# Two-layer trunk with recurrent, spatial-gating and attention branches and gated FFN

A Trainium2 kernel in Tile, and a series of changes to it. Each change is traced through the code, then its result is given.

Each layer projects normalised rows, runs a recurrent, a spatial-gating and an attention branch, merges them through gates, and ends with a feed-forward part in chunks of at most 512 columns; chunks 1 and 3 use `seven`, which forms a 2×2 block product from seven block products. Weights are staged by DMA and split by the scalar and vector engines into a high and a low float32r part, held in five single-slot ring tags each (`wh{i % RING}` and `wl{i % RING}`), and `products` issues three matmuls per term. Tags `b0` to `b3` (`acc_bank`) and `b4` to `b7` (`tp_bank(0)` to `tp_bank(3)`) each have one slot, one PSUM bank. `Flow` interleaves generator tasks with the matmul stream: every `atom_done` makes one `tick`, so yields count atoms. Semaphores follow from data dependencies, and a tile keeps its slot from its first write until all of its accesses are done.

## The inputs

The reference program's inputs, by name, type and shape:

~~~text
x: float32 [1, 256, 1024]
ln1_g: float32 [2, 1024]
w_in: float32 [2, 1024, 5632]
b_gate: float32 [2, 3072]
conv_w: float32 [2, 4, 256]
conv_b: float32 [2, 256]
lru_wa: float32 [2, 4, 64, 64]
lru_ba: float32 [2, 256]
lru_wi: float32 [2, 4, 64, 64]
lru_bi: float32 [2, 256]
lru_lambda: float32 [2, 256]
sg_ln_g: float32 [2, 256]
sg_ln_b: float32 [2, 256]
sg_w: float32 [2, 4, 128, 128]
sg_b: float32 [2, 4, 128]
q_norm_g: float32 [2, 64]
k_norm_g: float32 [2, 64]
lambda_q1: float32 [2, 64]
lambda_k1: float32 [2, 64]
lambda_q2: float32 [2, 64]
lambda_k2: float32 [2, 64]
subln_g: float32 [2, 128]
rel_bias: float32 [32, 4]
w_pa: float32 [2, 256, 1024]
w_pb: float32 [2, 256, 1024]
w_pc: float32 [2, 512, 1024]
w_o: float32 [2, 1024, 1024]
ln2_g: float32 [2, 1024]
w_ff_gate: float32 [2, 1024, 2816]
w_ff_up: float32 [2, 1024, 2816]
w_ff_down: float32 [2, 2816, 1024]
~~~

## The kernel

This version passes the check below. Parts that the changes do not touch are left out, as marked.

~~~python
import math
from contextlib import ExitStack
import numpy as np
import concourse.bass as bass
import concourse.tile as tile
from concourse import mybir
from concourse._compat import with_exitstack
from concourse.masks import make_identity
F32 = mybir.dt.float32
F32R = mybir.dt.float32r
AF = mybir.ActivationFunctionType
ALU = mybir.AluOpType
AX = mybir.AxisListType
PSUM = bass.MemoryType.PSUM
P = 128
D = 1024
S = 256
NR = S // P
DEPTH = 2
LRU = 256
SGW = 256
NG = 4
H = 4
DK = 64
DV = 128
FFN = 2816
CONV = 4
EPS = 1e-6
NBUCK = 32
MAXDIST = 2048
MASKED = -1e30
NW = 512
C_XG, C_UV, C_Q, C_K, C_V, C_GATE = 0, 1, 2, 3, 4, 5
NREL = S + P
STAGES = 6
AHEAD = 5
RING = 5
SEVEN = (1, 3)
LAST = 4
R_CONV, R_CB, R_BA, R_BI, R_LAM, R_SGB, R_QG, R_KG, R_SUB, R_END = (
    0, 16, 20, 24, 28, 32, 40, 42, 44, 46)
def bucket(rel):
    half = NBUCK // 2
    exact = half // 2
    n = abs(rel)
    if n >= exact:
        big = exact
        step = MAXDIST // exact
        while big < half - 1 and n ** (half - exact) * 1 >= (exact ** (half - exact)) * step ** (big + 1 - exact):
            big += 1
        n = big
    return n + (half if rel > 0 else 0)
def bucket_onehot():
    out = np.zeros((NBUCK, NREL), np.float32)
    for j in range(NREL - 1):
        out[bucket(j - (S - 1)), j] = 1.0
    return out
class Flow:
    def __init__(self):
        self.tasks = []
    def add(self, gen, wait=0):
        task = [wait, gen]
        self.tasks.append(task)
        return task
    def _advance(self, task):
        try:
            task[0] = next(task[1]) or 1
        except StopIteration:
            self.tasks.remove(task)
    def tick(self):
        for task in list(self.tasks):
            task[0] -= 1
            if task[0] <= 0:
                self._advance(task)
    def start(self, gen):
        self._advance(self.add(gen))
    def finish(self, *tasks):
        for task in tasks:
            while any(t is task for t in self.tasks):
                self._advance(task)
@with_exitstack
def trunk(ctx: ExitStack, tc: tile.TileContext, a: dict, onehot: bass.AP, out: bass.AP):
    nc = tc.nc
    def pool(name, bufs, **kw):
        return ctx.enter_context(tc.tile_pool(name=name, bufs=bufs, **kw))
# ... lines 86 to 96 left out
    def acc_bank():
        b = turn["acc"]
        turn["acc"] = (b + 1) % 4
        return psum.tile([P, NW], F32, tag=f"b{b}", name="acc")
    def tp_bank(b=None):
        if b is None:
            b = turn["tp"]
            turn["tp"] = (b + 1) % 4
        return psum.tile([P, NW], F32, tag=f"b{4 + b}", name="tp")
    def rows(w, k0, k, c0, c1):
        return w[k0 * P:(k0 + k) * P, c0:c1].rearrange("(k p) n -> p k n", p=P)
# ... lines 108 to 112 left out
    def unit(parts, slot=None):
        loads.append((slot, parts))
        return len(loads) - 1
    def plan(l):
        def cut(parts):
            cuts.append((unit(parts), []))
        def cols(w, c, n=4):
            for u in range(n):
                cut([(0, NW, rows(w, 2 * u, 2, c * NW, (c + 1) * NW))])
        def down_cut(k):
            cut([(0, D, wd[k * P:(k + 1) * P, :].unsqueeze(1))])
        def seven(c):
            def half(w, kh):
                return [rows(w, 4 * kh + 2 * u, 2, c * NW, (c + 1) * NW) for u in range(2)]
            b11, b21 = (half(a["w_ff_gate"][l], kh) for kh in range(2))
            b12, b22 = (half(a["w_ff_up"][l], kh) for kh in range(2))
            ks = iter(range(4 * c - 4, 4 * c))
            x = [unit([(0, NW, b11[u])], "merged") for u in range(2)]
            y = [unit([(0, NW, b12[u])], "qz") for u in range(2)]
            cuts.extend((x[u], [(x[u], b12[u]), (y[u], b22[u])]) for u in range(2))
            for u in range(2):
                cut([(0, NW, b21[u])])
            down_cut(next(ks))
            cuts.extend((x[u], [(x[u], b22[u])]) for u in range(2))
            down_cut(next(ks))
            down_cut(next(ks))
            cuts.extend((x[u], [(x[u], b21[u])]) for u in range(2))
            for u in range(2):
                cut([(0, NW, b22[u])])
            cuts.extend((y[u], []) for u in range(2))
            down_cut(next(ks))
            cuts.extend((x[u], []) for u in range(2))
# ... lines 145 to 147 left out
        for g in gates_order:
            if isinstance(g, tuple):
                cols(w_in, C_GATE + 2 * g[0] + g[1])
            else:
                n = int(g[-1])
                cols(a["w_pa"][l], n, 1)
# ... lines 154 to 157 left out
        for c in range(nfull + 1):
            if c in SEVEN:
                seven(c)
                continue
            if c < nfull:
                cols(a["w_ff_gate"][l], c)
                cols(a["w_ff_up"][l], c)
            else:
                lo, hi = c * NW, FFN
                for u in range(4):
# ... lines 168 to 180 left out
    def load():
        while state["loads"] < len(loads):
# ... lines 183 to 185 left out
            if slot is None:
# ... lines 187 to 190 left out
                state["out"] += 1
            else:
                tag = slot
                if sum(loads[j][0] == slot for j in staged) == 2:
                    return
            state["loads"] += 1
            if slot is None:
                st = ring.tile([P, 1024 // n, n], F32, tag=tag, name="st")
            else:
                st = work.tile([P, 1024 // n, n], F32, tag=tag, bufs=2, name="st")
            for lo, hi, src in parts:
                if i == 0:
                    for k in range(1024 // n):
                        nc.sync.dma_start(st[:, k:k + 1, lo:hi], src[:, k:k + 1, :])
                else:
                    state["load"] = nc.sync.dma_start(st[:, :, lo:hi], src).ins
            staged[i] = st
            if slot is None:
                return
    def make():
        for _ in making():
            pass
    def making():
# ... lines 214 to 218 left out
        wh = ring.tile(list(st.shape), F32R, tag=f"wh{i % RING}", name="wh")
        wl = ring.tile(list(st.shape), F32R, tag=f"wl{i % RING}", name="wl")
        made.append((wh, wl))
        for k in range(st.shape[1]) if i == 0 else (slice(None),):
            state["wh"] = nc.scalar.activation(wh[:, k], st[:, k], AF.Copy).ins
            state["wl"] = nc.vector.tensor_tensor(wl[:, k], st[:, k], wh[:, k].bitcast(F32), ALU.subtract).ins
# ... lines 225 to 231 left out
    def pump(most):
        if state["atom"] in (3, 4):
            with tc.issue_after(state["start"]):
                make()
            return
        free = sum(1 for t in freed if t <= state["atom"] - 2)
        while most and len(made) < len(cuts) and len(made) - free < RING:
            make()
            most -= 1
    def take():
        i = state["taken"]
        while len(made) <= i:
            make()
        state["taken"] += 1
        w = made[i]
        made[i] = None
        return w
    def release():
        freed.append(state["atom"])
    def atom_done():
        state["atom"] += 1
        pump(1)
        flow.tick()
    def products(acc, lhs, k, w, kk, cols, first, last, **kw):
        (ah, al), (wh, wl) = lhs, w
        nc.tensor.matmul(acc, ah[:, k, :], wh[:, kk, cols], start=first, stop=False, **kw)
        nc.tensor.matmul(acc, ah[:, k, :], wl[:, kk, cols], start=False, stop=False, **kw)
        state["pe"] = nc.tensor.matmul(acc, al[:, k, :], wh[:, kk, cols], start=False, stop=last, **kw).ins
    def project(sets, nunits, acc):
        for u in range(nunits):
            w = take()
            for r in range(NR):
                for kk in range(2):
                    k = 2 * u + kk
                    products(acc[r], sets[r][k // 4], k % 4, w, kk, slice(0, NW),
                             k == 0, k == 2 * nunits - 1)
                if r == NR - 1:
                    release()
                atom_done()
    def accs():
        return [acc_bank() for _ in range(NR)]
    def act_pair():
        ah = act.tile([P, 4, P], F32R, tag="ah", name="ah")
        al = act.tile([P, 4, P], F32R, tag="al", name="al")
        return ah, al
    def transpose(tp, src, k, at=0):
        for j in range(k):
            nc.tensor.transpose(tp[:, (at + j) * P:(at + j + 1) * P], src[:, j * P:(j + 1) * P], ident)
    def split(ps, k, scale=None):
        ah, al = act_pair()
        h_, l_ = (t[:, :k, :].rearrange("p k n -> p (k n)") for t in (ah, al))
        if scale is None:
            nc.scalar.activation(h_, ps[:, :k * P], AF.Copy)
            nc.vector.tensor_tensor(l_, ps[:, :k * P], h_.bitcast(F32), ALU.subtract)
        else:
            nc.scalar.activation(h_, ps[:, :k * P], AF.Copy, scale=scale)
            nc.vector.scalar_tensor_tensor(l_, ps[:, :k * P], scale, h_.bitcast(F32), ALU.mult, ALU.subtract)
        return ah, al
    def split_by_tile(ps, scales):
        ah, al = act_pair()
        for j in range(4):
            last = nc.scalar.activation(ah[:, j, :], ps[:, j * P:(j + 1) * P], AF.Copy, scale=scales[:, j:j + 1])
        for j in range(4):
            nc.vector.scalar_tensor_tensor(al[:, j, :], ps[:, j * P:(j + 1) * P], scales[:, j:j + 1],
                                           ah[:, j, :].bitcast(F32), ALU.mult, ALU.subtract)
        return (ah, al), last.ins
    def rsqrt_mean(out_, sums, n, width):
        nc.gpsimd.tensor_scalar(out_, sums, 1.0 / n, EPS, ALU.mult, ALU.add)
        nc.gpsimd.tensor_tensor(out_, out_, mhalf[:, :width], ALU.pow)
    class Norm:
        def __init__(self, i):
            self.gain = gain0 if i == 0 else gains[:, 8 * i:8 * i + 8]
            self.sq = [small.tile([P, 2], F32, tag=f"nsq{r}", name="nsq") for r in range(NR)]
            self.rstd = [small.tile([P, 1], F32, tag=f"rstd{r}", name="rstd") for r in range(NR)]
            self.sets = [[None, None] for _ in range(NR)]
        def operand(self, r, n):
            tp = tp_bank()
            transpose(tp, xs[r][:, n * NW:(n + 1) * NW], 4)
            self.sets[r][n], self.last = split_by_tile(tp, self.gain[:, 4 * n:4 * n + 4])
        def square(self, r, n):
            junk = work.tile([P, NW], mybir.dt.bfloat16, tag="junk", name="junk")
            nc.scalar.activation(junk, xs[r][:, n * NW:(n + 1) * NW], AF.Square,
                                 accum_out=self.sq[r][:, n:n + 1])
            if n == 1:
                t = small.tile([P, 1], F32, tag=f"nss{r}", name="nss")
                nc.gpsimd.tensor_tensor(t, self.sq[r][:, 0:1], self.sq[r][:, 1:2], ALU.add)
                rsqrt_mean(self.rstd[r], t, D, 1)
        def halves(self, n):
            for r in range(NR):
                self.operand(r, n)
                yield 1
            for r in range(NR):
                self.square(r, n)
                yield 1
    xs = [const.tile([P, D], F32, name=f"x{r}") for r in range(NR)]
    ident = const.tile([P, P], F32, name="ident")
    mhalf = const.tile([P, 8], F32, name="mhalf")
    grows = const.tile([2 * DEPTH * 8, P], F32, name="grows")
    gains = const.tile([P, 2 * DEPTH * 8], F32, name="gains")
    grow0 = const.tile([8, P], F32, name="grow0")
    gain0 = const.tile([P, 8], F32, name="gain0")
    vrows = const.tile([R_END, P], F32, name="vrows")
    lqk = const.tile([P, 4, DEPTH * DK], F32, name="lqk")
    relb = const.tile([NBUCK, H], F32, name="relb")
    oneh = const.tile([NBUCK, NREL], F32, name="oneh")
    vecs = const.tile([P, R_END], F32, name="vecs")
    c4 = const.tile([P, 4], F32, name="c4")
    cqz = const.tile([P, DEPTH, 2], F32, name="cqz")
    subv = const.tile([P, DEPTH], F32, name="subv")
    neglam = const.tile([P, DEPTH], F32, name="neglam")
    btile = const.tile([P, H, S], F32, name="btile")
    def lam_init(l):
        return 0.8 - 0.6 * math.exp(-0.3 * l)
    def load_x(r, n):
        nc.sync.dma_start(xs[r][:, n * NW:(n + 1) * NW], a["x"][0, r * P:(r + 1) * P, n * NW:(n + 1) * NW])
    def load_rows(some):
        for row, key, pat, kw in some:
            src = a[key].rearrange(pat, **kw) if pat else a[key]
            for c in range(P // src.shape[1]):
                nc.sync.dma_start(vrows[row:row + src.shape[0], c * src.shape[1]:(c + 1) * src.shape[1]], src)
# ... lines 352 to 362 left out
    def load_tables():
        nc.gpsimd.dma_start(relb, a["rel_bias"])
        nc.gpsimd.dma_start(oneh, onehot)
        for i, key in enumerate(("lambda_q1", "lambda_k1", "lambda_q2", "lambda_k2")):
            src = a[key].rearrange("(o l) d -> o (l d)", o=1)
            nc.gpsimd.dma_start(lqk[:, i, :], src.to_broadcast([P, DEPTH * DK]))
    def constants():
        tp = tp_bank()
        nc.tensor.transpose(tp[:, :R_END], vrows, ident[:R_END, :R_END])
        nc.vector.tensor_copy(vecs, tp[:, :R_END])
        sp = const.tile([P, 6, 4], F32, name="sp")
# ... lines 374 to 394 left out
        for l in range(DEPTH):
            nc.vector.tensor_scalar(subv[:, l:l + 1], vecs[:, R_SUB + l:R_SUB + l + 1],
                                    1.0 - lam_init(l), None, ALU.mult)
        tp = tp_bank()
        nc.tensor.matmul(tp[:H, :NREL], relb, oneh, start=True, stop=True)
        brow = const.tile([H, NREL], F32, name="brow")
        nc.vector.tensor_copy(brow, tp[:H, :NREL])
        row = dram.tile([1, H * NREL], F32, name="brow_dram")
        scr = dram.tile([P, H, NREL], F32, name="bscr")
# ... lines 404 to 415 left out
        dots = const.tile([P, 2, DEPTH], F32, name="dots")
# ... lines 417 to 426 left out
        ng = 2 * DEPTH * 8
        tp = tp_bank()
        nc.tensor.transpose(tp[:, :ng], grows, ident[:ng, :ng])
        nc.vector.tensor_copy(gains, tp[:, :ng])
    def layer_operands(l, dma):
        bd = lay.tile([P, 2, 2, P], F32, tag="bd", name="bd")
# ... lines 433 to 438 left out
        lngb = lay.tile([P, 2, SGW], F32, tag="lngb", name="lngb")
        for m, key in enumerate(("sg_ln_g", "sg_ln_b")):
            nc.sync.dma_start(lngb[:, m, :], a[key][l:l + 1, :].to_broadcast([P, SGW]))
        sgw = lay.tile([P, NG, P], F32, tag="sgw", name="sgw")
        dma.dma_start(sgw, a["sg_w"][l].rearrange("g t s -> t g s"))
        return bd, lngb, sgw
    def t2k(name):
        return work.tile([P, NW], F32, tag="t2k", bufs=8, name=name)
    def vec(row):
        return vecs[:, row:row + 1]
    def rglru(l, acc, rstd, bd, ysets):
        two = dict(t=2)
        xa_n = []
        for r in range(NR):
            t = work.tile([P, NW], F32, tag="nat", bufs=2, name="xan")
# ... lines 454 to 456 left out
        xaT = work.tile([P, 2, S + CONV - 1], F32, tag="xaT", name="xaT")
        gaT = t2k("gaT").rearrange("p (t s) -> p t s", **two)
        nc.gpsimd.memset(xaT[:, :, 0:CONV - 1], 0.0)
        for r in range(NR):
            tp = tp_bank()
            transpose(tp, xa_n[r], 4)
            tp3 = tp.rearrange("p (t s) -> p t s", t=4)
# ... lines 464 to 467 left out
        for t in range(2):
# ... lines 469 to 474 left out
            yield 1
        yield 14 if l == 0 else 2
        g_r, g_i, ga_, gw = (t2k(n).rearrange("p (t s) -> p t s", **two) for n in ("g_r", "g_i", "ga_", "gw"))
        for m, (dst, e, row) in enumerate(((g_r, ga_, R_BA), (g_i, gw, R_BI))):
            tp = tp_bank().rearrange("p (t s) -> p t s", **two)
            for t in range(2):
                nc.tensor.matmul(tp[:, t, :], bd[:, m, t, :], xc[:, t, :], start=True, stop=True)
# ... lines 482 to 522 left out
    def spatial(l, acc, rstd, lngb, sgw, ysets):
        u_n = work.tile([P, NR, SGW], F32, tag="u", name="u")
        v_n = work.tile([P, NR, SGW], F32, tag="vsg", name="vsg")
# ... lines 526 to 530 left out
        for r in range(NR):
            st = small.tile([P, 6], F32, tag="bnst", name="bnst")
            mv = small.tile([P, 2], F32, tag="bnmv", name="bnmv")
            rv = small.tile([P, 1], F32, tag="bnrv", name="bnrv")
# ... lines 535 to 539 left out
            rvs.append(rv)
        tp = tp_bank()
        for g in range(NG):
            nc.tensor.transpose(tp[:, g * P:(g + 1) * P], sgw[:, g, :], ident)
        wsT = lay.tile([P, NG, P], F32, tag="wsT", name="wsT")
# ... lines 545 to 554 left out
        yield 8
        tp = tp_bank().rearrange("p (r g c) -> p r g c", r=NR, g=NG)
        for g in range(NG):
            nc.tensor.matmul(tp[:, :, g, :], wsT[:, g, :], v_n[:, :, g * 64:(g + 1) * 64],
# ... lines 559 to 565 left out
        yield 4
        tp = tp_bank()
        for r in range(NR):
            transpose(tp, v_n[:, r, :], 2, at=2 * r)
# ... lines 570 to 575 left out
    def normed(acc, rstd, res):
        rrs = []
        for r in range(NR):
            sq = work.tile([P, NW], F32, tag="sq", bufs=2, name="sq")
            nc.scalar.activation(sq, acc[r], AF.Square, scale=rstd[r])
            ss = small.tile([P, 8], F32, tag="ss8", name="ss8")
            nc.vector.tensor_reduce(ss, sq.rearrange("p (g d) -> p g d", d=DK), AX.X, ALU.add)
            rr = small.tile([P, 8], F32, tag="rr8", name="rr8")
# ... lines 584 to 588 left out
        for r in range(NR):
            t = work.tile([P, NW], F32, tag="nat", bufs=2, name="qkn")
# ... lines 591 to 596 left out
    def queries(l, acc, rstd, qz):
        q_n = []
        yield from normed(acc, rstd, q_n)
        for r in range(NR):
            tp = tp_bank()
            transpose(tp, q_n[r], 4)
            qz[r] = work.tile([P, 2, H, P], F32, tag="qz", bufs=2, name="qz")
            for c in range(2):
                nc.scalar.activation(qz[r][:, c], tp.rearrange("p (h s) -> p h s", h=H), AF.Copy,
                                     scale=cqz[:, l, c:c + 1])
            yield 1
    def keys(acc, rstd, kT):
        k_n = []
        yield from normed(acc, rstd, k_n)
        for r in range(NR):
            tp = tp_bank()
            transpose(tp, k_n[r], 4)
            nc.vector.tensor_copy(kT[:, :, r * P:(r + 1) * P], tp.rearrange("p (h s) -> p h s", h=H))
            yield 1
    def attention(l, qz, kT, vv, ysets):
# ... lines 617 to 619 left out
        def scores(i):
            r, h = heads[i]
            nk = (r + 1) * P
            tp = tp_bank(1 + i % 2).rearrange("p (c k) -> p c k", c=2)
            st = work.tile([P, 2, S], F32, tag="s", bufs=3, name="s")
            nm = small.tile([P, 2], F32, tag="nm", bufs=3, name="nm")
            ss = small.tile([P, 2], F32, tag="ssum", bufs=3, name="ssum")
# ... lines 627 to 634 left out
        def differ(i):
            r, h = heads[i]
            nk = (r + 1) * P
            st, ss = live[i]
            if h == 0:
                rec[r] = small.tile([P, H, 2], F32, tag="rec", name="rec")
            nc.vector.reciprocal(rec[r][:, h, :], ss)
            nr = small.tile([P, 1], F32, tag="nratio", name="nratio")
            nc.vector.scalar_tensor_tensor(nr, rec[r][:, h, 1:2], neglam[:, l:l + 1], ss[:, 0:1],
                                           ALU.mult, ALU.mult)
            nc.vector.scalar_tensor_tensor(st[:, 0, :nk], st[:, 1, :nk], nr, st[:, 0, :nk], ALU.mult, ALU.add)
        def turned(i):
            r, h = heads[i]
            st, _ = live[i]
            ta = tp_bank(3)
            transpose(ta, st[:, 0, :], r + 1)
            at = work.tile([P, 2, P], F32, tag="at", bufs=2, name="at")
            nc.scalar.activation(at[:, :r + 1, :], ta[:, :(r + 1) * P].rearrange("p (j s) -> p j s", s=P), AF.Copy)
            live[i] = at
        def values(i):
            r, h = heads[i]
            if h == 0:
                o_ps[r] = tp_bank(0)
            at = live.pop(i)
            for j in range(r + 1):
                nc.tensor.matmul(o_ps[r][:, h * DV:(h + 1) * DV], at[:, j, :], vv[j][:, h * DV:(h + 1) * DV],
                                 start=(j == 0), stop=(j == r))
        def finish(r):
            o = work.tile([P, H, DV], F32, tag="o", bufs=2, name="o")
            nc.vector.tensor_tensor(o, o_ps[r].rearrange("p (h e) -> p h e", h=H),
                                    rec[r][:, :, 0:1].to_broadcast([P, H, DV]), ALU.mult)
            sq = work.tile([P, NW], F32, tag="sq", bufs=2, name="sqo")
            nc.scalar.activation(sq, o.rearrange("p h e -> p (h e)"), AF.Square)
            yield 1
            ss = small.tile([P, H], F32, tag="sso", name="sso")
            nc.vector.tensor_reduce(ss, sq.rearrange("p (h e) -> p h e", h=H), AX.X, ALU.add)
            ro = small.tile([P, H], F32, tag="ro", name="ro")
            rsqrt_mean(ro, ss, DV, H)
            yield 2
            nc.vector.tensor_tensor(o, o, ro.unsqueeze(2).to_broadcast([P, H, DV]), ALU.mult)
            yield 1
            tp = tp_bank(3)
            transpose(tp, o.rearrange("p h e -> p (h e)"), 4)
            ysets[r][1] = split(tp, 4, subv[:, l:l + 1])
        n = len(heads)
        for i in range(n + 4):
            if i >= 4 and heads[i - 4][1] == H - 1:
                flow.start(finish(heads[i - 4][0]))
            if 0 <= i - 3 < n:
                values(i - 3)
            if 0 <= i - 2 < n:
                turned(i - 2)
            if 0 <= i - 1 < n:
                differ(i - 1)
            if i < n:
                scores(i)
            yield 2
    def layer(l, norm1, operands):
        rstd = norm1.rstd
        bd, lngb, sgw = operands
        ysets = [[act_pair(), None] for _ in range(NR)]
        qz, vv = [None] * NR, []
        kT = work.tile([P, H, S], F32, tag="kT", name="kT")
        def win_chunk():
            acc = accs()
            project(norm1.sets, 4, acc)
            return acc
        def copy_v(acc):
            for r in range(NR):
                t = work.tile([P, NW], F32, tag="vv", bufs=2, name="vv")
                nc.scalar.activation(t, acc[r], AF.Copy, scale=rstd[r])
                vv.append(t)
            yield 1
        acc = win_chunk()
        ta = flow.add(rglru(l, acc, rstd, bd, ysets))
        if l == 0:
            flow.add(constants())
        acc = win_chunk()
        tb = flow.add(spatial(l, acc, rstd, lngb, sgw, ysets))
        acc = win_chunk()
        tq = flow.add(queries(l, acc, rstd, qz))
        acc = win_chunk()
        tk = flow.add(keys(acc, rstd, kT))
        acc = win_chunk()
        tv = flow.add(copy_v(acc))
        flow.tick()
        flow.finish(tv)
        flow.finish(ta, tb, tq, tk)
        flow.add(attention(l, qz, kT, vv, ysets))
        tg = {}
        merged = [None, None]
        def gate(b, n, bg, acc):
            for r in range(NR):
                t = t2k("tg")
                nc.vector.scalar_tensor_tensor(t, acc[r], rstd[r], bg, ALU.mult, ALU.add)
                nc.scalar.activation(t, t, AF.Tanh, scale=0.5)
                tg[b, n, r] = t
            yield 1
        def weigh(b, n, acc):
            for r in range(NR):
                g = tg.pop((b, n, r))
                m = merged[r][:, n * NW:(n + 1) * NW]
                nc.vector.scalar_tensor_tensor(g if b else m, g, 1.0, acc[r], ALU.add, ALU.mult)
                if b:
                    eng = nc.vector if n and b == 2 else nc.gpsimd
                    eng.tensor_tensor(m, m, g, ALU.add)
            yield 1
        msets = [[None, None] for _ in range(NR)]
        def merged_operand(n):
            for r in range(NR):
                tp = tp_bank()
                transpose(tp, merged[r][:, n * NW:(n + 1) * NW], 4)
                msets[r][n] = split(tp, 4)
                yield 1
        def merge(n):
            for b in range(3):
                acc = accs()
                k0 = (0, 2, 0)[b]
                nu = (1, 1, 2)[b]
                for u in range(nu):
                    w = take()
                    for r in range(NR):
                        for kk in range(2):
                            products(acc[r], ysets[r][b // 2], k0 + 2 * u + kk, w, kk, slice(0, NW),
                                     u == 0 and kk == 0, u == nu - 1 and kk == 1)
                        if r == NR - 1:
                            release()
                        atom_done()
                flow.add(weigh(b, n, acc))
                if n == 1 and b == 0:
                    flow.add(merged_operand(0), 1)
        bgs = {}
        def bias_load(g):
            bg = work.tile([P, NW], F32, tag="bg", bufs=2, name="bg")
            c0 = g[0] * D + g[1] * NW
            nc.gpsimd.dma_start(bg, a["b_gate"][l:l + 1, c0:c0 + NW].to_broadcast([P, NW]))
            bgs[g] = bg
        order = [g for g in gates_order if isinstance(g, tuple)]
        for r in range(NR):
            merged[r] = work.tile([P, D], F32, tag="merged", bufs=2, name="merged")
        bias_load(order[0])
        for g in gates_order:
            if isinstance(g, tuple):
                i = order.index(g)
                if i + 1 < len(order):
                    bias_load(order[i + 1])
                flow.add(gate(*g, bgs.pop(g), win_chunk()))
            else:
                flow.finish(*list(flow.tasks))
                merge(int(g[-1]))
        norm2 = Norm(2 * l + 1)
        def residual(n, acc):
            for r in range(NR):
                xh = xs[r][:, n * NW:(n + 1) * NW]
                nc.vector.scalar_tensor_tensor(xh, acc[r], 0.5, xh, ALU.mult, ALU.add)
            yield 1
            yield from norm2.halves(n)
        flow.tick()
        flow.add(merged_operand(1), 1)
        for n in range(2):
            acc = accs()
            project(msets, 4, acc)
            flow.add(residual(n, acc))
        nxt = Norm(2 * (l + 1)) if l + 1 < DEPTH else None
        rstd2 = norm2.rstd
        hsets = {}
        def hidden(c, sg, us, w, banks):
            for r in range(NR):
                nc.vector.scalar_tensor_tensor(sg[r][:, :w], us[r], rstd2[r], sg[r][:, :w], ALU.mult, ALU.mult)
            yield 1
            for r in range(NR):
                tp = tp_bank(banks[r])
                transpose(tp, sg[r], w // P)
                hsets[c, r] = split(tp, w // P)
                yield 1
        def silu(gs, w, sg):
            for r in range(NR):
                t = t2k("sg")
                nc.scalar.activation(t[:, :w], gs[r], AF.Silu, scale=rstd2[r])
                sg.append(t)
            yield 1
        s_ops = {}
        def block_sums():
            t = {}
            for r in range(NR):
                for n in range(2):
                    ah, al = norm2.sets[r][n]
                    t[r, n] = t2k("sum").rearrange("p (k n) -> p k n", n=P)
                    nc.gpsimd.tensor_tensor(t[r, n], ah.bitcast(F32), al.bitcast(F32), ALU.add)
                    yield 1
            for name, o, p, q, op in (("s1", (1, 1), (1, 0), (1, 1), ALU.subtract),
                                      ("s3", (1, 0), (0, 0), (1, 0), ALU.subtract),
                                      ("s2", (0, 0), (1, 1), (0, 0), ALU.subtract),
                                      ("s4", (0, 1), (0, 1), (0, 0), ALU.add)):
                nc.gpsimd.tensor_tensor(t[o], t[p], t[q], op)
                yield 1
                if name == "s1":
                    sh, sl = (work.tile([P, 4, P], F32R, tag="vv", bufs=2, name=n) for n in ("sh", "sl"))
                else:
                    sh, sl = (sums.tile([P, 4, P], F32R, tag=n, name=n) for n in ("sh", "sl"))
                nc.scalar.activation(sh, t[o], AF.Copy)
                nc.vector.tensor_tensor(sl, t[o], sh.bitcast(F32), ALU.subtract)
                s_ops[name] = sh, sl
                yield 1
        def block(bank, lhs, first):
            for u in range(2):
                w = take()
                for kk in range(2):
                    k = 2 * u + kk
                    products(bank, lhs, k, w, kk, slice(0, NW), first and k == 0, k == 3, skip_group_check=True)
                release()
                atom_done()
        def half_hidden(c, r, t, sg):
            nc.vector.scalar_tensor_tensor(sg, t, rstd2[r], sg, ALU.mult, ALU.mult)
            yield 1
            tp = tp_bank(3)
            transpose(tp, sg, 4)
            hsets[c, r] = split(tp, 4)
            yield 1
        def seven(c):
            (a11, a12), (_, a22) = norm2.sets
            ks = iter(range(4 * c - 4, 4 * c))
            x, w, z = tp_bank(2), tp_bank(0), tp_bank(1)
            def copy(bank):
                t = t2k("part")
                nc.scalar.activation(t, bank, AF.Copy)
                return t
            def gate0(t):
                nc.vector.tensor_tensor(t, t, w, ALU.add)
                nc.scalar.activation(t, t, AF.Silu, scale=rstd2[0])
                yield 1
            block(x, a11, True)
            g0 = copy(x)
            block(w, a12, True)
            flow.start(gate0(g0))
            down_units([next(ks)])
            block(z, s_ops["s1"], True)
            u1 = copy(z)
            down_units([next(ks)])
            down_units([next(ks)])
            block(x, s_ops["s2"], False)
            u0 = copy(x)
            block(z, s_ops["s4"], False)
            nc.vector.tensor_tensor(u0, z, u0, ALU.subtract)
            t0 = flow.add(half_hidden(c, 0, u0, g0), 1)
            block(x, s_ops["s3"], False)
            nc.vector.tensor_tensor(u1, u1, x, ALU.subtract)
            down_units([next(ks)])
            flow.finish(t0)
            block(x, a22, False)
            g1 = t2k("sg")
            nc.scalar.activation(g1, x, AF.Silu, scale=rstd2[1])
            return flow.add(half_hidden(c, 1, u1, g1), 1)
        def gate_up(c):
            sg = []
            if c < nfull:
                ga = accs() if c == 0 else [tp_bank(0), tp_bank(1)]
                project(norm2.sets, 4, ga)
                ts = flow.add(silu(ga, NW, sg))
                ua = accs() if c == 0 else [tp_bank(2), tp_bank(3)]
                project(norm2.sets, 4, ua)
                flow.finish(ts)
                return flow.add(hidden(c, sg, ua, NW, (0, 1) if c else (3, 3)))
            ga = [tp_bank(0), tp_bank(1)]
            project(norm2.sets, 4, ga)
            flow.finish(flow.add(silu([t[:, :rest] for t in ga], rest, sg)))
            return flow.add(hidden(c, sg, [t[:, rest:] for t in ga], rest, (2, 3)))
        downs = {}
        def down(k, w, r, n):
            products(downs[r, n], hsets[k // 4, r], k % 4, w, 0, slice(n * NW, (n + 1) * NW),
                     k == 0, k == nk_down - 1)
        def down_units(ks):
            if not downs:
                for n in range(2):
                    for r in range(NR):
                        downs[r, n] = acc_bank()
            for k in ks:
                w = take()
                for n in range(2):
                    for r in range(NR):
                        down(k, w, r, n)
                    if n == 1:
                        release()
                    atom_done()
        def last_units(ks):
            ws = [take() for k in ks]
            for n in range(2):
                if nxt is None:
                    for r in range(NR):
                        for k, w in zip(ks, ws):
                            down(k, w, r, n)
                        atom_done()
                        xh = xs[r][:, n * NW:(n + 1) * NW]
                        nc.vector.tensor_tensor(xh, xh, downs[r, n], ALU.add)
                        nc.sync.dma_start(out[0, r * P:(r + 1) * P, n * NW:(n + 1) * NW], xh)
                else:
                    for k, w in zip(ks, ws):
                        for r in range(NR):
                            down(k, w, r, n)
                        if n == 1:
                            release()
                        atom_done()
                    flow.add(added(n))
        def added(n):
            for r in range(NR):
                xh = xs[r][:, n * NW:(n + 1) * NW]
                nc.vector.tensor_tensor(xh, xh, downs[r, n], ALU.add)
            yield 1
            yield from nxt.halves(n)
        flow.add(block_sums(), 2)
        th = None
        for c in range(nfull + 1):
            if c in SEVEN:
                th = seven(c)
                continue
            if th is not None and c - 1 in SEVEN:
                before = th
                th = gate_up(c)
                flow.finish(before)
            else:
                th = gate_up(c)
            if 1 <= c < nfull:
                down_units(range(4 * c - 4, 4 * c))
                flow.finish(th)
        ks = list(range(4 * nfull - 4, nk_down))
        down_units(ks[:-LAST])
        flow.finish(th)
        if nxt is not None:
            ops = layer_operands(l + 1, nc.sync)
        last_units(ks[-LAST:])
        if nxt is None:
            return None
        return nxt, ops
    def gain_rows(i):
        return a["ln2_g" if i % 2 else "ln1_g"][i // 2].rearrange("(k p) -> k p", p=P)
    def first_halves():
        for r in range(NR):
            with tc.issue_after(state["pe"]):
                norm.operand(r, 1)
            state["start"] = norm.last
            yield 1
        with tc.issue_after(norm.last):
            for n in range(2):
                for r in range(NR):
                    norm.square(r, n)
        yield 1
    with tc.manual_schedule():
        load_x(0, 0)
        nc.sync.dma_start(grow0, gain_rows(0))
        load()
        load_x(1, 0)
        load()
        load_x(0, 1)
        load_x(1, 1)
        load()
        load()
        nc.gpsimd.memset(mhalf, -0.5)
        make_identity(nc, ident)
        nc.scalar.activation(mhalf[:, 0:1], mhalf[:, 0:1], AF.Copy)
        nc.gpsimd.memset(btile[0:64, :, S - 64:S], MASKED)
        tp = tp_bank()
        nc.tensor.transpose(tp[:, :8], grow0, ident[:8, :8])
        nc.vector.tensor_copy(gain0, tp[:, :8])
        load_rows(vectors[:6])
        norm = Norm(0)
        first = making()
        next(first)
        norm.operand(0, 0)
        list(first)
        norm.operand(1, 0)
        load_rows(vectors[6:])
        make()
    operands = layer_operands(0, nc.gpsimd)
    load_tables()
    for i in range(2 * DEPTH):
        nc.gpsimd.dma_start(grows[8 * i:8 * i + 8, :], gain_rows(i))
    flow.add(first_halves(), 1)
    res = norm, operands
    for l in range(DEPTH):
        res = layer(l, *res)
_INS = ["x", "ln1_g", "w_in", "b_gate", "conv_w", "conv_b", "lru_wa", "lru_ba", "lru_wi", "lru_bi",
        "lru_lambda", "sg_ln_g", "sg_ln_b", "sg_w", "sg_b", "q_norm_g", "k_norm_g", "lambda_q1",
        "lambda_k1", "lambda_q2", "lambda_k2", "subln_g", "rel_bias", "w_pa", "w_pb", "w_pc", "w_o",
        "ln2_g", "w_ff_gate", "w_ff_up", "w_ff_down"]
def kernel(**inputs):
    import concourse.bacc as bacc
    from concourse.bass_utils import run_bass_kernel_spmd
    nc = bacc.Bacc("TRN2", target_bir_lowering=False, num_devices=1)
    arrays, aps = {}, {}
    def given(name, arr):
        arrays[f"in_{name}_dram"] = arr
        return nc.dram_tensor(f"in_{name}_dram", arr.shape, mybir.dt.from_np(arr.dtype),
                              kind="ExternalInput").ap()
    for name in _INS:
        aps[name] = given(name, np.ascontiguousarray(inputs[name]))
    onehot = given("bucket_onehot", bucket_onehot())
    out = nc.dram_tensor("out_0_dram", (1, S, D), F32, kind="ExternalOutput").ap()
    with tile.TileContext(nc) as tc:
        trunk(tc, aps, onehot, out)
    r = run_bass_kernel_spmd(nc, [arrays], core_ids=[0])
    return r.results[0]["out_0_dram"]
~~~

## The check

Each version is built for the chip and then run in the instruction-level simulator with its race detector on. The run must end, and the outputs must be finite and agree with the reference within bounds. A version can fail by a data race (a PSUM bank conflict among them), a semaphore race, a deadlock, NaN or inf, wrong values, a read of memory that it has not written, or a refusal by the build. The simulator fills memory that was never written with NaN and refuses most reads of bytes that still belong to an earlier tile. Tile gives a tile its slot at its first write; tiles of one tag take their slots in the order in which the code first writes them, while other ready work may be reordered; a deadlock over slots is found when the kernel is built.

## Change 1, to the kernel above

~~~diff
--- before.py
+++ after.py
@@ -846,7 +846,7 @@
                 atom_done()
         def half_hidden(c, r, t, sg):
             nc.vector.scalar_tensor_tensor(sg, t, rstd2[r], sg, ALU.mult, ALU.mult)
-            yield 1
+            yield 3
             tp = tp_bank(3)
             transpose(tp, sg, 4)
             hsets[c, r] = split(tp, 4)
@@ -854,7 +854,7 @@
         def seven(c):
             (a11, a12), (_, a22) = norm2.sets
             ks = iter(range(4 * c - 4, 4 * c))
-            x, w, z = tp_bank(2), tp_bank(0), tp_bank(1)
+            x, w = tp_bank(0), tp_bank(1)
             def copy(bank):
                 t = t2k("part")
                 nc.scalar.activation(t, bank, AF.Copy)
@@ -868,6 +868,7 @@
             block(w, a12, True)
             flow.start(gate0(g0))
             down_units([next(ks)])
+            z = tp_bank(2)
             block(z, s_ops["s1"], True)
             u1 = copy(z)
             down_units([next(ks)])
@@ -880,7 +881,6 @@
             block(x, s_ops["s3"], False)
             nc.vector.tensor_tensor(u1, u1, x, ALU.subtract)
             down_units([next(ks)])
-            flow.finish(t0)
             block(x, a22, False)
             g1 = t2k("sg")
             nc.scalar.activation(g1, x, AF.Silu, scale=rstd2[1])
@@ -888,13 +888,14 @@
         def gate_up(c):
             sg = []
             if c < nfull:
-                ga = accs() if c == 0 else [tp_bank(0), tp_bank(1)]
+                first, second = ((1, 2), (0, 3)) if c - 1 in SEVEN else ((0, 1), (2, 3))
+                ga = accs() if c == 0 else [tp_bank(b) for b in first]
                 project(norm2.sets, 4, ga)
                 ts = flow.add(silu(ga, NW, sg))
-                ua = accs() if c == 0 else [tp_bank(2), tp_bank(3)]
+                ua = accs() if c == 0 else [tp_bank(b) for b in second]
                 project(norm2.sets, 4, ua)
                 flow.finish(ts)
-                return flow.add(hidden(c, sg, ua, NW, (0, 1) if c else (3, 3)))
+                return flow.add(hidden(c, sg, ua, NW, first if c else (3, 2)))
             ga = [tp_bank(0), tp_bank(1)]
             project(norm2.sets, 4, ga)
             flow.finish(flow.add(silu([t[:, :rest] for t in ga], rest, sg)))
~~~

The change moves `x`, `w` and `z` in `seven` to banks 0, 1 and 2, allocates `z` later, drops `flow.finish(t0)`, lengthens the yield in `half_hidden`, and reassigns banks in `gate_up`. Two things are to be checked: whether `hidden`'s bank-2 tile for `c == 0` is written and read before `z`'s first write, and whether `half_hidden`'s bank-3 transposes precede `ua`'s first write there.

`hidden` for `c == 0` is added with wait 0. The units of `block(x, a11, True)` give ticks 1 and 2, those of `block(w, a12, True)` ticks 3 and 4. Tick 1 scales, tick 2 transposes row 0 into bank 3, and tick 3 transposes row 1 into bank 2 and reads it in `split`. `down_units([next(ks)])` takes ticks 5 and 6, and only then does `block(z, s_ops["s1"], True)` write bank 2. So `z` waits only for accesses already issued.

The second `half_hidden` is added with wait 1 as `seven` returns. In `gate_up`, atom 1 scales, and `yield 3` puts the bank-3 transposes and `split` at atom 4. `ua`, with `second` equal to `(0, 3)`, is first written after the 8 atoms of `ga`. The first `half_hidden` used bank 3 on its own fourth tick, the last atom of `down_units`, so the dropped finish leaves nothing unset.

`ga` in banks 1 and 2 follows the last reads of `w` and `z`, and `ua[0]` follows the Silu that reads `x`. No tile waits for a later access.

Verdict: it passes the check.

Result: the version passed the check.

## Change 2, to the kernel above

~~~diff
--- before.py
+++ after.py
@@ -846,7 +846,7 @@
                 atom_done()
         def half_hidden(c, r, t, sg):
             nc.vector.scalar_tensor_tensor(sg, t, rstd2[r], sg, ALU.mult, ALU.mult)
-            yield 1
+            yield 3
             tp = tp_bank(3)
             transpose(tp, sg, 4)
             hsets[c, r] = split(tp, 4)
@@ -854,7 +854,7 @@
         def seven(c):
             (a11, a12), (_, a22) = norm2.sets
             ks = iter(range(4 * c - 4, 4 * c))
-            x, w, z = tp_bank(2), tp_bank(0), tp_bank(1)
+            x, w = tp_bank(0), tp_bank(1)
             def copy(bank):
                 t = t2k("part")
                 nc.scalar.activation(t, bank, AF.Copy)
@@ -868,6 +868,7 @@
             block(w, a12, True)
             flow.start(gate0(g0))
             down_units([next(ks)])
+            z = tp_bank(2)
             block(z, s_ops["s1"], True)
             u1 = copy(z)
             down_units([next(ks)])
@@ -876,11 +877,10 @@
             u0 = copy(x)
             block(z, s_ops["s4"], False)
             nc.vector.tensor_tensor(u0, z, u0, ALU.subtract)
-            t0 = flow.add(half_hidden(c, 0, u0, g0), 1)
+            flow.add(half_hidden(c, 0, u0, g0), 1)
             block(x, s_ops["s3"], False)
             nc.vector.tensor_tensor(u1, u1, x, ALU.subtract)
             down_units([next(ks)])
-            flow.finish(t0)
             block(x, a22, False)
             g1 = t2k("sg")
             nc.scalar.activation(g1, x, AF.Silu, scale=rstd2[1])
~~~

The change puts `x`, `w` and `z` of `seven` in banks 0, 1 and 2, allocates `z` later, removes `flow.finish(t0)`, and lengthens the yield in `half_hidden`. Two things are to be checked: whether both `half_hidden` tasks set their `hsets` entries before `down` reads them, and whether `gate_up`'s `ga` and `ua` first write banks 0 to 3 only after all accesses to earlier tiles there are issued.

The first `half_hidden` is added with wait 1 after `block(z, s_ops["s4"], False)`. Its ticks are two atoms of `block(x, s_ops["s3"], False)` and two of `down_units([next(ks)])`: the first scales, and after `yield 3` the fourth transposes, splits and sets `hsets[c, 0]`. The second task scales at atom 1 of the next `gate_up` and sets `hsets[c, 1]` at atom 4 of 16. `down` reads these entries for `k` from `4 * c` to `4 * c + 3`, in the `down_units` that follows `flow.finish(before)`. Both are set first.

In that `gate_up`, `ga` takes banks 0 and 1. `x` was last read by the Silu into `g1`, and `w` by `gate0`, both issued inside `seven`. `ua` takes banks 2 and 3 after 8 atoms. `z` was last read by `nc.vector.tensor_tensor(u0, z, u0, ALU.subtract)`, and the second task's bank-3 tile was read by `split` at atom 4.

Bank 2 is also free for `z` itself: `hidden` uses banks `(3, 3)` for `c == 0`, and before `c == 3` the call `flow.finish(th)` has issued the reads of `ua`. Every wait points backwards.

Verdict: it passes the check.

Result: the version passed the check.

## Change 3, on top of change 1

~~~diff
--- before.py
+++ after.py
@@ -846,7 +846,7 @@
                 atom_done()
         def half_hidden(c, r, t, sg):
             nc.vector.scalar_tensor_tensor(sg, t, rstd2[r], sg, ALU.mult, ALU.mult)
-            yield 3
+            yield 1
             tp = tp_bank(3)
             transpose(tp, sg, 4)
             hsets[c, r] = split(tp, 4)
@@ -877,7 +877,7 @@
             u0 = copy(x)
             block(z, s_ops["s4"], False)
             nc.vector.tensor_tensor(u0, z, u0, ALU.subtract)
-            t0 = flow.add(half_hidden(c, 0, u0, g0), 1)
+            flow.add(half_hidden(c, 0, u0, g0), 1)
             block(x, s_ops["s3"], False)
             nc.vector.tensor_tensor(u1, u1, x, ALU.subtract)
             down_units([next(ks)])
~~~

The change shortens the yield in `half_hidden` from 3 to 1 and no longer keeps the task of its first call in `t0`. Two things are to be checked: whether `half_hidden`'s transposes into bank 3, now issued earlier, follow all accesses to that bank's previous tile, and whether `hsets[c, 0]` is set before `down` reads it with no explicit finish on that task.

With `yield 1`, the first `half_hidden` scales at the first atom of `block(x, s_ops["s3"], False)` and transposes into bank 3 at the second. For `c == 1` the tile before it there is row 0 of `hidden`, placed by `(3, 2)`; it was transposed and split at tick 2 of `seven`, sixteen atoms earlier. For `c == 3` it is `ua[1]` of chunk 2, placed by `second` as `(0, 3)`; its reads in `hidden` were issued before `flow.finish(th)` returned. The second `half_hidden` transposes at atom 2 of `gate_up`, after the first one's `split`, and `ua` comes after atom 8. Each holder of the slot has had all its accesses issued.

`hsets[c, 0]` is set in the same advance as those transposes, and the first atom of the next `down_units` ends the task. `down` reads the entry from `k = 4 * c` on, in the `down_units` after `gate_up(c + 1)` and its 16 atoms. The version it starts from has no `flow.finish(t0)` either, so nothing else uses the name `t0`, and the entry is ready without a finish.

Verdict: it passes the check.

Result: the version passed the check.

## Change 4, on top of change 1

~~~diff
--- before.py
+++ after.py
@@ -846,7 +846,7 @@
                 atom_done()
         def half_hidden(c, r, t, sg):
             nc.vector.scalar_tensor_tensor(sg, t, rstd2[r], sg, ALU.mult, ALU.mult)
-            yield 3
+            yield 1
             tp = tp_bank(3)
             transpose(tp, sg, 4)
             hsets[c, r] = split(tp, 4)
@@ -854,7 +854,7 @@
         def seven(c):
             (a11, a12), (_, a22) = norm2.sets
             ks = iter(range(4 * c - 4, 4 * c))
-            x, w = tp_bank(0), tp_bank(1)
+            x, w, z = tp_bank(2), tp_bank(0), tp_bank(1)
             def copy(bank):
                 t = t2k("part")
                 nc.scalar.activation(t, bank, AF.Copy)
~~~

The change shortens the yield in `half_hidden` to 1 and assigns `x`, `w` and `z` banks 2, 0 and 1 at the top of `seven`, keeping the later `z = tp_bank(2)`. Two things are to be checked: whether `x` has had its last access before that later `z` is first written, and whether `hidden`'s bank-2 tile for `c == 0` can get its slot alongside `x`.

`x` is now `tp_bank(2)`, first written by `block(x, a11, True)`. When `block(z, s_ops["s1"], True)` reaches the later `z = tp_bank(2)`, `x` still has its `s2`, `s3` and `a22` blocks and the Silu ahead. `z` could not get the bank's one slot there, which is a fault in itself, but another tile stands between the two.

`hidden` for `c == 0` uses banks `(3, 2)`. Tick 1, after the first write of `x`, scales; tick 2 transposes row 0 into bank 3; tick 3, after the first unit of `w`, transposes row 1 into bank 2. The order in bank 2 is `x`, `hidden`, `z`, so `hidden` meets the block first.

Its `split` makes `hsets[0, 1]`, which the first `down_units` needs for `r = 1`. Counting the cuts of `plan`'s `seven` from 0, that unit holds cut 4, and with `RING = 5` cut 9 needs the same `wh` slot. Cut 9 feeds `block(x, s_ops["s2"], False)`. `hidden` waits for `x`, `x` for cut 9, cut 9 for `down`, and `down` for `hidden`. The build deadlocks.

Verdict: it deadlocks.

Result: the version deadlocked.

~~~text
DeadlockException: Deadlock detected!
Tile st_2575 (needed by I-2576, InstDMACopy from kernel.py::206) is waiting for a slot of tag 'qz' of pool 'work' (bufs=2); all of that tag's slots are held by st_1999, st_2001.
Tile bg_4276 (needed by I-4277, InstDMACopy from kernel.py::770) is waiting for a slot of tag 'bg' (without tag= or offset=, a tile's tag is its name) of pool 'work' (bufs=2); all of that tag's slots are held by bg_4135, bg_4137.
Tile st_2571 (needed by I-2572, InstDMACopy from kernel.py::206) is waiting for a slot of tag 'merged' of pool 'work' (bufs=2); all of that tag's slots are held by st_1995, st_1997.
Tile st_2365 (needed by I-2366, InstDMACopy from kernel.py::206) is waiting for a slot of tag 'st1' of pool 'ring' (bufs=1); all of that tag's slots are held by st_2187.
[cut]
~~~

## Change 5, to the kernel above

~~~diff
--- before.py
+++ after.py
@@ -846,7 +846,7 @@
                 atom_done()
         def half_hidden(c, r, t, sg):
             nc.vector.scalar_tensor_tensor(sg, t, rstd2[r], sg, ALU.mult, ALU.mult)
-            yield 1
+            yield 3
             tp = tp_bank(3)
             transpose(tp, sg, 4)
             hsets[c, r] = split(tp, 4)
~~~

The change lengthens the first yield in `half_hidden` from 1 to 3, so its transposes and `split` come two ticks later. Two things are to be checked: whether the second `half_hidden` of `seven` writes and reads its bank-3 tile before `gate_up` first writes `ua` there, and whether the first one's `hsets[c, 0]` is complete by `flow.finish(t0)` with `u0` and `g0` still valid.

The second `half_hidden` is added with wait 1 as `seven` returns. In the following `gate_up`, atom 1 of `ga` scales; `yield 3` counts down over atoms 2 and 3, and atom 4 issues the transposes into `tp_bank(3)` and the `split` that reads them. `project(norm2.sets, 4, ga)` has 4 units of 2 atoms, so `ua[1]` first writes bank 3 after atom 8. Its slot then waits only for reads issued at atom 4.

The first task is added before `block(x, s_ops["s3"], False)`. The two atoms of that block and the two of `down_units([next(ks)])` are its four ticks, so `hsets[c, 0]` is assigned on the fourth, just before `flow.finish(t0)`, which only runs the generator to its end. `u0` is read at the first of these ticks; `g0` is rewritten there and read by the transposes at the fourth. Both are `t2k` tiles, held until their last access. After `g0` only `u1` and `u0` take `t2k` slots, of 8, until the `g1` tile after the finish. Both stay valid.

Verdict: it passes the check.

Result: the version passed the check.
